# A change to a kernel

A Trainium2 kernel in raw Bass. Each change is traced through the code before it is run; then its result is given, and at the end why.

## The inputs

From the reference program:

~~~python
D_MODEL = 1024
BATCH = 1
SEQ = 512
DEPTH = 1
HEAD_DIM = 64
NSA_HEADS = 8
NSA_KV_HEADS = 2
NSA_REP = NSA_HEADS // NSA_KV_HEADS
CMP_LEN = 32
CMP_STRIDE = 16
CMP_HIDDEN = 256
SLC_LEN = 64
SLC_COUNT = 16
WINDOW = 512
DSA_HEADS = 8
KV_LATENT = 128
IDX_HEADS = 8
IDX_DIM = 64
IDX_TOPK_MAX = 256
N_HEADS_TOTAL = NSA_HEADS + DSA_HEADS
MIX_WIDTH = N_HEADS_TOTAL * HEAD_DIM
N_BUCKETS = 32
BUCKET_EXACT = 16
BUCKET_MAX_DIST = 128
N_EXPERTS = 32
TOP_K = 4
D_EXPERT = D_MODEL
SWIGLU_LIMIT = 7.0
SWIGLU_ALPHA = 1.702
MOE_BLOCK = 128
Q_BLOCK = 128
SLC_Q_BLOCK = 32
FORCE_SCORE = 1e4
LN_EPS = 1e-5
RMS_EPS = 1e-6
DEEPNORM_ALPHA = (2 * DEPTH) ** 0.25
DEEPNORM_BETA = (8 * DEPTH) ** -0.25
IN_COLS = sum(IN_SPLITS)
kernel_name = 'hybrid_nsa_dsa_moe_deepnorm_block'
~~~

The reference program's inputs, by name, type and shape:

~~~text
x: float32 [1, 512, 1024]
c: float32 [1, 1024]
w_ada: float32 [1, 1024, 6144]
b_ada: float32 [1, 6144]
w_in: float32 [1, 1024, 2528]
cmp_k_pos: float32 [1, 32, 64]
cmp_k_w1: float32 [1, 2048, 256]
cmp_k_w2: float32 [1, 256, 64]
cmp_v_pos: float32 [1, 32, 64]
cmp_v_w1: float32 [1, 2048, 256]
cmp_v_w2: float32 [1, 256, 64]
ckv_gain: float32 [1, 128]
kidx_gain: float32 [1, 64]
kidx_bias: float32 [1, 64]
w_uk: float32 [1, 8, 128, 64]
w_uv: float32 [1, 8, 128, 64]
nsa_out_gain: float32 [1, 512]
dsa_out_gain: float32 [1, 512]
rel_bias: float32 [32, 16]
w_out: float32 [1, 1024, 1024]
ln1_gain: float32 [1, 1024]
ln1_bias: float32 [1, 1024]
w_router: float32 [1, 1024, 32]
b_router: float32 [1, 32]
w_gate: float32 [1, 32, 1024, 1024]
b_gate: float32 [1, 32, 1024]
w_up: float32 [1, 32, 1024, 1024]
b_up: float32 [1, 32, 1024]
w_down: float32 [1, 32, 1024, 1024]
b_down: float32 [1, 32, 1024]
ln2_gain: float32 [1, 1024]
ln2_bias: float32 [1, 1024]
~~~

## The kernel

This version passes the check below. Parts that the changes do not touch are left out, as marked.

~~~python
import math
from contextlib import ExitStack
import concourse.bass as bass
import numpy as np
from concourse import mybir
T = 512
D = 1024
P = 128
QT = T // P
KC = D // P
DH = 64
NH = 8
# ... lines 13 to 39 left out
GT = 32
NX = 128
NXL = NX + 4
# ... lines 43 to 45 left out
FIRST_A, FIRST_B = 0, 1
# ... lines 47 to 49 left out
def build_layer(nc, a, out):
    f32, bf16, i32, u32 = mybir.dt.float32, mybir.dt.bfloat16, mybir.dt.int32, mybir.dt.uint32
    ALU, ACT, AX = mybir.AluOpType, mybir.ActivationFunctionType, mybir.AxisListType
    ds = bass.ds
    ctx = ExitStack()
    with ctx:
        def sb(name, shape, dt=f32):
            return ctx.enter_context(nc.sbuf_tensor(name, shape, dt))
        def sem(name):
            return ctx.enter_context(nc.semaphore(name))
        arena = sb("arena", [P, 48, D])
        ring = arena[:, 0:24, :]
        att = arena[:, 24:40, :].rearrange("p a b -> p (a b)")
        hT = arena[:, 40:44, :].rearrange("p a (c t) -> p (a c) t", t=T)
        pa = arena[:, 44:48, :].rearrange("p a b -> p (a b)")
        ringf = ring[:, :, :].rearrange("p a b -> p (a b)")
        hTf = hT[:, :, :].rearrange("p a b -> p (a b)")
        w_in = ringf[:, 0:KC * IN_COLS].rearrange("p (k n) -> p k n", k=KC)
        ada1 = att[:, :].rearrange("p (k n) -> p k n", k=KC)
        def part(first, *shape):
# ... lines 70 to 72 left out
            v = att[:, first:first + n]
# ... lines 74 to 122 left out
        st = small[:, 236:260].rearrange("p (q n) -> p q n", q=QT)
        mv = small[:, 260:268].rearrange("p (q n) -> p q n", q=QT)
        ss4, rs4, rk4 = small[:, 268:272], small[:, 272:276], small[:, 276:280]
        usum, umin = small[:, 280:376], small[:, 376:472]
        rsum = small[:, 472:568]
        max8 = small[:, 568:576]
        cnt, need = small[:, 576:577], small[:, 577:578]
        kin = work.rearrange("p (q n) -> p q n", q=QT)
        w2 = ringf[:, 20224:20480].rearrange("p (s f d) -> p s f d", s=2, f=2)
        wukv = ringf[:, 20480:21504].rearrange("p (s h d) -> p s h d", s=2, h=NH)
        sel_s = ringf[:, 21504:23040].rearrange("p (q t) -> p q t", q=3)
        E_sb = ringf[0:16, 21504:21504 + EW]
        selm = ringf[:, 23040:23808].bitcast(bf16).rearrange("p (q t) -> p q t", q=3)
        ada_bias = ringf[:, 20480:21504].rearrange("p (u n) -> p u n", u=4)
        rst, msq, rtmp = small[:, 580:584], small[:, 584:588], small[:, 588:592]
        ones = ringf[:, 24096:24224]
        cone = ringf[:, 24320:24576].bitcast(bf16)
        banks = ctx.enter_context(nc.psum_tensor("banks", [P, 8, 512], f32))
        bank = [banks[:, n, :] for n in range(8)]
        YB = [(bank[m], bank[n]) for m, n in ((7, 0), (1, 2), (3, 4), (1, 2))]
        XB = [(bank[m], bank[n]) for m, n in ((4, 5), (6, 7), (2, 3), (4, 5))]
        e_d = nc.dram_tensor("bias_by_distance", (16, EW), f32).ap()
        w_out = ringf[:, 8192:16384].rearrange("p (k n) -> p k n", k=KC)
        ada_ring = [ringf[:, n * 4096:(n + 1) * 4096].rearrange("p (k n) -> p k n", k=KC) for n in range(4)]
        ada_half = ada_ring + ada_ring
        rows = [att[:, n * D:(n + 1) * D] for n in (0, 1, 2, 3, 6)]
        g1r, sc2r, sh2r, ln1g, ln1b = rows[0:5]
        ln2g, ln2b = arena[:, 24, :], arena[:, 25, :]
        x1 = xn
        yt = ringf[:, 16384:18432].rearrange("p (u n) -> p u n", u=2)
        h2 = ringf[:, 18432:20480].rearrange("p (u n) -> p u n", u=2)
        h2T = [v.rearrange("p (k t) -> p k t", k=KC) for v in (ringf[:, 20480:21504], hTf[:, 0:1024], hTf[:, 1024:2048], ringf[:, 20480:21504])]
        ada_part = ringf[:, 22016:22784].rearrange("p (u n) -> p u n", u=3)
        w_rt = ringf[:, 23808:24064].rearrange("p (k e) -> p k e", k=KC)
        b_rt = ringf[:, 24064:24096]
        ms = master[:, :, :].rearrange("p a b -> p (a b)")
        cb = cbias[:, :, :].rearrange("p a b -> p (a b)")
        TG = cb[:, 0:198].bitcast(bf16).rearrange("p (q e n) -> p q e n", q=QT, n=3)
        posr = cb[:, 200:332].rearrange("p (q n) -> p q n", q=QT)
        moe_cst = cb[:, 332:365]
        iota4 = moe_cst[:, M_IOTA:M_IOTA + GT].unsqueeze(1).to_broadcast([P, 4, GT])
        TGk = cb[:, 365:377].bitcast(bf16).rearrange("p (q n) -> p q n", q=QT)
        ends_i = cb[:, 445:448].bitcast(i32)
        slot_tok, backv, warm = cb[:, 409:410], cb[:, 410:411], cb[:, 411:412]
        land_i, item_i = ([ms[:, 400 * v + c:400 * v + c + w].bitcast(i32) for v in range(2)] for c, w in ((0, NX + 2), (136, NXL)))
        perm_i, done_i, done7_i, base_i = ([ms[:, 400 * v + c:400 * v + c + NE].bitcast(i32) for v in range(2)] for c in (272, 304, 336, 368))
        G2 = cst[:, 256:512]
        lnst = misc[:, 768:816].rearrange("p (q n) -> p q n", q=QT)
        lnmv = misc[:, 816:824].rearrange("p (q n) -> p q n", q=QT)
        lnr = misc[:, 824:832].rearrange("p (n q) -> p n q", q=QT)
        val = misc[:, 832:840].rearrange("p (n v) -> p n v", v=2)
        held = misc[:, 840:846].rearrange("p (n v) -> p n v", v=2)
        idx_g, idx_s = misc[:, 846:847].bitcast(u32), misc[:, 847:848].bitcast(u32)
        lg, sel, eq4, cum4, ex4 = (ringf[:, 21504 + 128 * n:21632 + 128 * n].rearrange("p (q e) -> p q e", q=QT) for n in range(5))
# ... lines 177 to 182 left out
        kth, parity = tc[:, M_K - M_TIE:M_K - M_TIE + NX], tc[:, M_PAR - M_TIE:M_PAR - M_TIE + NX]
        ecol = tc[:, M_E - M_TIE:M_E - M_TIE + 1]
        steps = ringf[0:NE, 22592:23120].rearrange("p (e k) -> p e k", k=16)
        n33, key = ringf[0:NE, 23120:23153], ringf[0:NE, 23160:23193]
        tA, tB, tC = (ringf[0:NE, 23200 + 32 * n:23232 + 32 * n] for n in range(3))
        ccol = [ringf[0:NE, 23296 + n:23297 + n] for n in range(24)]
        other_row, curve = (ringf[0:NE, 22592 + 64 * n:22624 + 64 * n] for n in range(2))
        gap_row, chosen_row, square_row, rises = (cst[0:NE, 512 + NE * n:544 + NE * n] for n in range(4))
        nearest, taken = misc[0:NE, 800:801], misc[0:NE, 801:802]
        second2, rest2, size2, place2, before2, start2, ending2, order2, start1, moved = (misc[0:NE, 802 + n:803 + n] for n in range(10))
        kth7, parity7 = (banks[0:NE, 7, 128 * n:128 * n + 128] for n in range(2))
        iota7 = banks[:, 7, 352:480]
        place7, part7, ident7 = (banks[0:NE, 7, 256 + NE * n:288 + NE * n] for n in range(3))
        size_row = cb[0:NE, 413:445]
        starts2 = misc[0:NE, 768:800]
        items2 = identb[0:NE, :]
        loads2, diag2 = (cb[0:NE, 377 + 16 * n:393 + 16 * n].bitcast(bf16) for n in range(2))
        cols2, one2 = cb[0:NE, 198:200].bitcast(bf16), cb[0:NE, 412:413].bitcast(bf16)
        trib = identb
        gcl = cst[:, 0:256]
        sig, ucl = (bank[n][:, 0:256] for n in (5, 6))
        yb, xg = (misc[:, 256 * n:256 * n + 256] for n in range(2))
        hTe = misc[:, 512:768].rearrange("p (k t) -> p k t", k=KC)
# ... lines 206 to 213 stand in the diff
        ft = ringf[:, 4096:8192].rearrange("p (q n) -> p q n", q=QT)
        ada_d = nc.dram_tensor("conditioning", (3, D), f32).ap()
        h2_d = nc.dram_tensor("moe_input", (4 * T, D // 4), f32).ap()
        acc_d = nc.dram_tensor("moe_output", (4 * T, D // 4), f32).ap()
        h2_rows = h2_d.rearrange("(t j) n -> t (j n)", j=4)
        acc_rows = acc_d.rearrange("(t j) n -> t (j n)", j=4)
        bias_d = nc.dram_tensor("expert_bias", (4 * NE, 768), f32).ap()
        bias_rows_d = bias_d.rearrange("(e j) n -> e j n", j=4)
        loads = {}
        def loaded(name):
            if name not in loads:
                loads[name] = sem("ld_" + name)
            return loads[name]
        chain_s = {k: sem("own_" + k) for k in ("dve", "act", "pool")}
        s_bias = sem("bias_table_ready")
        s_bias_sb = sem("bias_table_in_sbuf")
        s_silu = sem("silu_ready")
        s_xT = sem("xT_ready")
        s_ada = sem("ada_ready")
        s_adaT = sem("ada_columns_ready")
        s_hT = sem("hT_ready")
        s_proj = sem("proj_done")
        s_pev = [sem("proj_evac_dve"), sem("proj_evac_act")]
# ... lines 237 to 254 left out
        s_isc = sem("index_score_used")
        s_S = sem("logits_done")
        s_ttr = sem("biased_ready")
        s_exp = sem("exp_ready")
        s_nrm = sem("probs_ready")
        s_T = sem("probs_transposed")
        s_Tev = sem("probsT_in_sbuf")
        s_PV = sem("pv_done")
        s_O, s_oev, s_sq = sem("pair_done"), sem("pair_in_sbuf"), sem("squares_ready")
        s_ss, s_rt, s_mix = sem("squares_summed"), sem("inverse_roots_ready"), sem("mix_ready")
        s_rb = sem("inverse_roots_spread")
        s_sel = sem("selection_ready")
        s_gT, s_gTev = sem("gelu_transposed"), sem("geluT_in_sbuf")
        s_cS, s_cSub, s_cExp, s_cN = sem("cmp_logits"), sem("cmp_shifted"), sem("cmp_exp"), sem("cmp_probs")
        s_cT, s_cTev = sem("cmp_T"), sem("cmp_T_in_sbuf")
        s_hTa, s_gsig, s_tab, s_idb = sem("hT_ready_act"), sem("gates_ready"), sem("table_row_ready"), sem("square_bf16_ready")
        s_quart, s_qev = sem("ada_quarters_done"), sem("ada_quarters_in_sbuf")
        s_y, s_yrd = sem("w_out_done"), sem("y_used")
        s_lv, s_lr, s_xh, s_h2, s_h2st = sem("ln_var"), sem("ln_root"), sem("xhat_ready"), sem("h2_ready"), [sem(f"h2_stored{n}") for n in range(2)]
        s_ab, s_x1 = sem("ln_rows_ready"), sem("x1_ready")
        s_rT, s_rTev, s_rl, s_rex, s_rnm = sem("h2_transposed"), sem("h2T_in_sbuf"), sem("router_logits"), sem("router_exp"), sem("router_max")
        s_selb, s_pos, s_tables = sem("selected_ready"), sem("positions_done"), sem("tables_ready")
        s_rows2, s_pos2 = sem("table_rows_ready"), sem("table_products_done")
        s_below = sem("rows_below_down_units_free")
# ... lines 279 to 285 stand in the diff
        s_gu, s_dn = sem("gate_up_slot_used"), sem("down_slot_used")
        s_oh, s_rtm, s_idx = sem("one_hot_ready"), sem("slots_done"), sem("slot_indices_ready")
        s_val, s_ws, s_ix = sem("slot_values_in_turn"), sem("slot_values_moved_on"), sem("scatter_indices_ready")
        s_g, s_sc = sem("gathered"), sem("scattered")
        s_xe = sem("rows_transposed")
        s_a, s_gdr, s_sig, s_urd = sem("gate_up_done"), sem("gate_read"), sem("sigmoid_ready"), sem("up_read")
        s_pr, s_act = sem("gated_ready"), sem("activations_ready")
        s_at, s_c, s_yb = sem("activations_transposed"), sem("down_done"), sem("y_weighted")
        s_al = [sem(f"moe_output{q}_loaded") for q in range(QT)]
        s_fo, s_out = sem("final_ready"), sem("stored")
        s_past, s_dpast = sem("pool_past_waits"), sem("dve_past_waits")
        proj = [(False, q, nat[:, q, :]) for q in range(QT)]
        proj += [(True, QI + P * j, qiT[:, j, :]) for j in range(4)]
        proj += [(True, KCC, kcT), (True, VCC, vcT), (True, KSC, ksT), (True, KWC, kwT)]
        proj += [(True, QN + P * j, qnT[:, j, :]) for j in range(4)]
        proj += [(True, QD + P * j, qdT[:, j, :]) for j in range(4)]
        NPJ = len(proj)
        def w_in_part(col):
            return 0 if col >= NAT else 1 if col >= QI else 4 if col >= QD else 2 if col >= KCC else 3
        def last_step(p):
            return 8 * p + 7 if p < 4 else 4 * p + 19
        def bias_rows(p):
            return (p, p + 4) if p < 4 else (2 * p, 2 * p + 1)
        def half_of(h):
            return slice(h * DH, (h + 1) * DH)
        def index_bank(n):
            return 4 if n % 2 == (n >= 8) else 6
        def pj_scale(i):
            return -0.125 if (i >= 12) else None
        def pj_wait(eng, i):
            if i < 8:
                eng.wait_ge(s_pev[i % 2], i // 2 + 1)
            else:
                eng.wait_ge(s_pev[1], i - 3)
        blocks = ExitStack()
        block = blocks.enter_context(nc.Block())
        @block.sync
        def _(sp):
            def load(name, dst, src):
                sp.dma_start(dst, src).then_inc(loaded(name), 16)
            def row_load(n, src):
                dst = rows[n] if n < 5 else arena[:, 19 + n, :]
                load("rows", dst, src.to_broadcast([P, D]))
            def ada_load(n):
                c0 = (2, 2, 4, 4, 3, 3, 5, 5)[n] * D + (n % 2) * 512
                load(f"ada{n // 2}", ada_half[n], a["w_ada"][0, :, c0:c0 + 512].rearrange("(k p) n -> p k n", p=P))
            load("cst", cst[:, :], a["k_cst"])
            load("tab", onehot, a["k_onehot"])
            load("tab", tab[0:N_BUCKETS, :], a["rel_bias"])
            with nc.allow_non_contiguous_dma(reason="small vectors with features on partitions"):
                load("bada", cT, a["c"].rearrange("b (k p) -> p (b k)", p=P))
                load("bada", badaT, a["b_ada"][:, 0:2 * D].rearrange("b (k p) -> p (b k)", p=P))
            load("x0", xn[:, 0, :], a["x"][0, 0:P, :])
            for part2 in range(4):
                load(f"ada{part2}", ada1[:, 2 * part2:2 * part2 + 2, :],
                     a["w_ada"][0, part2 * 256:(part2 + 1) * 256, 0:2 * D].rearrange("(k p) n -> p k n", p=P))
            for n, (src, dst, w) in enumerate(W_IN_MOVES):
                if n == 4:
                    load("x", xn[:, 1:QT, :], a["x"][0, P:T, :].rearrange("(q p) n -> p q n", p=P))
                load(f"w_in{w_in_part(dst)}", w_in[:, :, dst:dst + w],
                     a["w_in"][0, :, src:src + w].rearrange("(k p) n -> p k n", p=P))
            with nc.allow_non_contiguous_dma(reason="small vectors with features on partitions"):
                for s, n in enumerate(("cmp_k_pos", "cmp_v_pos")):
                    load("small", pos2[:, s, :], a[n][0].rearrange("(l p2) d -> (p2 d) l", p2=2))
                load("small", ckvg, a["ckv_gain"].rearrange("a p -> p a"))
                for half in range(2):
                    hs = slice(half * DH, (half + 1) * DH)
                    load("small", kig[hs], a["kidx_gain"].rearrange("a p -> p a"))
                    load("small", kib[hs], a["kidx_bias"].rearrange("a p -> p a"))
# ... lines 355 to 379 left out
            for s, src in enumerate((kcT, vcT)):
                for g in range(NG):
                    for lp in range(2):
                        sp.dma_start(X[lp * DH:(lp + 1) * DH, s, g, 0:T - 1],
                                     src[g * DH:(g + 1) * DH, lp:T - 1 + lp]).then_inc(s_X, 16)
            sp.wait_ge(s_proj, 12)
            for m in range(2):
                load("w1", w1[1][:, :, m, :], a["cmp_v_w1"][0].rearrange("(k m p) f -> p m k f", m=2, p=P)[:, m])
            sp.wait_ge(s_proj, NPJ)
            sp.wait_ge(s_cmp, 1)
            for n in range(4):
                ada_load(n)
            for n, c in enumerate((2, 4, 3, 5)):
                for j in range(4):
                    c0 = c * D + 256 * j
                    load("ada_bias", ada_bias[32 * j:32 * j + 32, n, :], a["b_ada"][:, c0:c0 + 256].to_broadcast([32, 256]))
            sp.wait_ge(s_sel, 3)
            load("w_rt", w_rt, a["w_router"][0].rearrange("(k p) n -> p k n", p=P))
            load("w_rt", b_rt, a["b_router"].to_broadcast([P, NE]))
            masters_after(0)
            sp.wait_ge(s_quart, 2)
            ada_load(4)
            ada_load(5)
            masters_after(1)
            sp.wait_ge(s_quart, 3)
            ada_load(6)
            ada_load(7)
# ... lines 407 to 418 stand in the diff
                sp.dma_start(arena[:, rows2, :], src).then_inc(s_wd[q] if ready is None else ready, 16)
            def bias_load(sem_, c0, c1, e, b):
                dst = brow[1:P:GT, b, c0:c1]
                if type(b) is not int:
                    dst = dst.rearrange("p a n -> p (a n)")
# ... lines 424 to 432 stand in the diff
            load("w_out", w_out[:, 4:8, :], a["w_out"][0, 512:1024, :].rearrange("(k p) n -> p k n", p=P))
            masters_after(3)
            sp.wait_ge(s_qev, 4)
            load("ada_d", ada_d.rearrange("u (j n) -> j u n", j=4), ada_part[0:P:32, :, :])
            sp.wait_ge(s_O, 4)
            for n, name in enumerate(("b_gate", "b_up", "b_down")):
                load("b_exp", bias_d[:, 256 * n:256 * n + 256], a[name][0].rearrange("e (j n) -> (e j) n", j=4))
            sp.wait_ge(loaded("ada_d"), 16)
            for n in range(3):
                row_load(n, ada_d[n:n + 1, :])
            row_load(3, a["ln1_gain"])
            row_load(4, a["ln1_bias"])
            masters_after(4)
            masters_after(5)
            sp.wait_ge(s_T, NS)
            load("x", x1, a["x"].rearrange("b (q p) n -> p (b q) n", p=P))
# ... lines 449 to 461 stand in the diff
                sp.wait_ge(s_x1, q + 1)
                sp.dma_start(acc_rows[q * P:(q + 1) * P, :], x1[:, q, :]).then_inc(s_zst, 16)
            rows_out(0)
            rows_out(1)
            rows_out(2)
            sp.wait_ge(s_idb, 2)
            load("cst", moe_cst, a["k_moe"][:, 0:M_TIE])
# ... lines 469 to 483 stand in the diff
            bias_load(s_bd, 512, 768, eB, 1)
            for n in range(2):
                sp.wait_ge(s_h2st[n], 32)
            sp.wait_ge(s_rT, QT)
            for q in (0, 1):
                down_load(q, eA, 0)
            for q in (0, 1):
                down_load(q, eB, 24, s_wdb)
            sp.wait_ge(s_zst, 16 * QT)
            for q in (2, 3):
                down_load(q, eB, 24, s_wdb)
            sp.wait_ge(s_below, 1)
            for q in (2, 3):
                down_load(q, eA, 0)
            sp.wait_ge(s_wdb, 64)
            for q in range(4):
                sp.wait_ge(s_wd[q], 16)
                sp.sem_inc(s_wd[q], 16)
            sp.wait_ge(s_tables, 1)
            n_items = sp.value_load(ends_i[0:1, 0:1], min_val=NE, max_val=NX)
            def reload(x, v):
                e = ds(sp.value_load(perm_i[v][0:1, ds(x, 1)], min_val=0, max_val=NE - 1), 1)
                done = sp.value_load(done_i[v][0:1, ds(x, 1)], min_val=1, max_val=NX)
                done7 = sp.value_load(done7_i[v][0:1, ds(x, 1)], min_val=7, max_val=7 * NX)
                b = sp.value_load(base_i[v][0:1, ds(x, 1)], min_val=0, max_val=1)
                first = b * 24
# ... lines 510 to 523 stand in the diff
                for q in range(4):
                    if q == 3:
                        sp.wait_ge(s_c, done + 1)
                    elif q:
                        sp.wait_ge(s_dn, done * 3 + q)
                    sp.wait_ge(s_wd[q], x * 16)
                    down_load(q, e, first)
            with sp.Fori(2, CHOSEN_FIRST + 2) as x:
                reload(x, 0)
            sp.wait_ge(s_tables, 2)
            with sp.Fori(CHOSEN_FIRST + 2, NE) as x:
                reload(x, 1)
            sp.wait_ge(s_gu, n_items * 7)
            row_load(5, a["ln2_gain"])
            row_load(6, a["ln2_bias"])
            sp.wait_ge(s_sc, n_items * 16 + 32)
            for q in range(QT):
                sp.dma_start(acc[:, q, :], acc_rows[q * P:(q + 1) * P, :]).then_inc(s_al[q], 16)
            for q in range(QT):
                sp.wait_ge(s_fo, q + 1)
                sp.dma_start(out[0, q * P:(q + 1) * P, :], ft[:, q, :]).then_inc(s_out, 16)
            sp.wait_ge(s_out, 16 * QT)
        @block.gpsimd
        def _(pool):
# ... lines 548 to 564 left out
            def link(ins):
                own[0] += 1
                ins.then_inc(chain_s["pool"], 1)
                pool.wait_ge(chain_s["pool"], own[0])
            def squares(p):
                pool.wait_ge(s_oev, p + 1)
                n, first = p // 4, p % 4 == 0
                own_sq = sqs[n] if first else sq[:, 2 * n + 1, :]
                if first:
# ... lines 574 to 587 left out
            pool.wait_ge(loaded("rows"), 80)
# ... lines 589 to 606 left out
            def gather(ready, free):
                pool.wait_ge(s_idx, ready)
                if free is not None:
# ... lines 610 to 618 left out
            def scatter(moved, weighted, landed):
                pool.wait_ge(s_ix, moved)
                pool.wait_ge(s_yb, weighted)
                pool.wait_ge(s_sc, landed)
# ... lines 623 to 637 left out
            n_items = pool.value_load(ends_i[0:1, 0:1], min_val=NE, max_val=NX)
# ... lines 639 to 646 left out
        def _(pe):
# ... lines 648 to 658 left out
            def x_transposes(q):
                for k in range(KC):
# ... lines 661 to 665 left out
            for k in range(KC):
                if k % 2 == 0:
                    pe.wait_ge(loaded(f"ada{k // 2}"), 16)
                for c in range(4):
                    last = nc.tensor.matmul(bank[7][32 * c:32 * c + 32, :], siluc[:, k:k + 1].to_broadcast([P, 32]),
                                            ada1[:, k, c * 512:(c + 1) * 512], start=(k == 0), stop=(k == KC - 1))
# ... lines 672 to 745 left out
            for i, (tr, where, _dst) in enumerate(proj):
# ... lines 747 to 762 left out
                for k in range(KC):
                    if not tr:
                        last = nc.tensor.matmul(b[:, 0:NATW], hT[:, k, where * P:(where + 1) * P],
                                                w_in[:, k, NAT:NAT + NATW], start=(k == 0), stop=(k == KC - 1))
                        continue
                    last = nc.tensor.matmul(b[:, :], w_in[:, k, where:where + P], hT[:, k, :], start=(k == 0), stop=(k == KC - 1))
# ... lines 769 to 779 left out
            def quarters_part(i, m):
# ... lines 781 to 783 left out
                for k in (2 * m, 2 * m + 1):
                    for j in range(4):
                        last = nc.tensor.matmul(bank[7][32 * j:32 * j + 32, 0:256], siluc[:, k:k + 1].to_broadcast([P, 32]),
                                                ada_half[2 * i + j // 2][:, k, (j % 2) * 256:(j % 2 + 1) * 256],
                                                start=(k == 0), stop=(k == KC - 1))
# ... lines 789 to 810 left out
            def mixed(q, n, k0, k1):
                for k in range(k0, k1):
                    pe.wait_ge(s_mix, k + 1 if k >= 4 else 4)
                    last = nc.tensor.matmul(YB[q][n][:, :], mixT[:, k, q * P:(q + 1) * P], w_out[:, k, n * 512:(n + 1) * 512],
                                            start=(k == 0), stop=(k == KC - 1))
                if k1 == KC:
# ... lines 817 to 836 left out
            def logits(s):
# ... lines 838 to 840 left out
                if s == 32 and masked is False:
# ... lines 842 to 864 left out
            def outputs(s):
# ... lines 866 to 882 left out
                if p < 4 and s == last_step(p):
                    pe.wait_ge(s_cTev, 2)
                    rows32 = slice(CP * p, CP * p + CP)
# ... lines 886 to 905 left out
            for n in range(2):
                mixed(0, n, 4, KC)
            mixed(1, 1, 0, 4)
            for n in range(2):
                mixed(1, n, 4, KC)
            def router_transposes(q):
# ... lines 912 to 915 left out
                for k in range(KC):
                    last = nc.tensor.transpose(bank[b + k // 4][:, (k % 4) * P:(k % 4 + 1) * P], h2[:, q % 2, k * P:(k + 1) * P], ident)
                last.then_inc(s_rT, 1)
            def router_logits(q):
                pe.wait_ge(s_rTev, 2 * q + 2)
                for k in range(KC):
                    last = nc.tensor.matmul(bank[7 if q < 3 else 0][:, q * NE:(q + 1) * NE], h2T[q][:, k, :], w_rt[:, k, :], start=(k == 0), stop=(k == KC - 1))
                last.then_inc(s_rl, 1)
            for n in range(2):
                mixed(2, n, 0, KC)
            pe.wait_ge(s_yrd, 2)
            mixed(3, 0, 0, KC)
# ... lines 928 to 930 left out
            mixed(3, 1, 0, KC)
# ... lines 932 to 946 left out
            for q in range(QT):
                nc.tensor.matmul(bank[6][0:NE, 0:NE], cone[:, 0:NE], selb[:, q, :], start=(q == 0), stop=(q == QT - 1))
            for q in range(QT):
                last = nc.tensor.matmul(bank[6][0:NE, NE:NE + 1], selb[:, q, :], cone[:, 0:1], start=(q == 0), stop=(q == QT - 1))
            last.then_inc(s_pos, 1)
            for n in range(4):
                last = nc.tensor.matmul(bank[n][:, :], cone[:, 0:P], cone[:, :], start=True, stop=True)
            last.then_inc(s_open, 1)
            def slots():
                for q in range(QT):
                    last = nc.tensor.matmul(bank[4][:, 0:6], OH[:, q, :], TGk[:, q, :], start=(q == 0), stop=(q == QT - 1))
                last.then_inc(s_rtm, 1)
            pe.wait_ge(s_selb, 3)
            for q in range(QT):
                last = nc.tensor.matmul(bank[4][:, 0:3], OH[:, q, :], TGk[:, q, 0:3], start=(q == 0), stop=(q == QT - 1))
            last.then_inc(s_pos, 1)
            pe.wait_ge(s_oh, 1)
            for q in range(QT):
                last = nc.tensor.matmul(bank[4][:, 3:6], OH[:, q, :], TGk[:, q, 3:6], start=(q == 0), stop=(q == QT - 1))
            last.then_inc(s_rtm, 1)
            def strip(j):
                return slice(GT * j, GT * j + GT)
            def quarter(j):
                return slice(256 * j, 256 * j + 256)
# ... lines 971 to 980 stand in the diff
                pe.wait_ge(s_wd[q], landed)
                for c in range(2):
                    for j in range(4):
                        last = nc.tensor.matmul(bank[2 * b + 1][strip(j), 0:256], actT[:, q, c, :], DN(b, q, c)[:, quarter(j)],
                                                start=False, stop=(q == 3 and c == 1), skip_group_check=True)
                last.then_inc(s_c if q == 3 else s_dn, 1)
            def down_begins(b, landed, ready):
                pe.wait_ge(s_at, ready)
                pe.wait_ge(s_db, ready)
                for q in (0, 1):
                    down(b, q, landed)
            pe.sem_inc(s_gu, 6)
            pe.sem_inc(s_dn, 2)
            pe.wait_ge(s_oh, 2)
            pe.wait_ge(s_idx, 1)
            slots()
            pe.wait_ge(loaded("cst"), 48)
            pe.wait_ge(s_gb, 1)
            pe.wait_ge(s_xe, 1)
            for k in range(KC):
                gate_up(0, k, 64 if k >= 4 else 32)
            def land(m, v):
                return pe.value_load(land_i[v][0:1, ds(m, 1)], min_val=0, max_val=NE - 1)
            def table_products(v):
# ... lines 1005 to 1015 left out
            def gate_up_begins(b, m, at):
                pe.wait_ge(s_gb, m + 1)
                pe.wait_ge(s_xe, m + 1)
                for k in range(6):
                    gate_up(b, k, at * 32 + 32)
            def second_half(b, m, at, at1):
                down_begins(1 - b, at1 * 16 + 16, m)
                for k in (6, 7):
                    gate_up(b, k, at * 32 + 32)
# ... lines 1025 to 1040 left out
            n_items = pe.value_load(ends_i[0:1, 0:1], min_val=NE, max_val=NX)
            n_pairs = pe.value_load(ends_i[0:1, 1:2], min_val=NE // 2, max_val=NX // 2)
# ... lines 1043 to 1069 left out
        def _(act):
# ... lines 1071 to 1075 left out
            for q in range(QT):
                act.wait_ge(s_xT, q + 1)
                for k in range(4, KC):
                    nc.scalar.activation(hT[:, k, q * P:(q + 1) * P], XB[q][1][:, (k - 4) * P:(k - 3) * P], ACT.Identity, bias=adaT[:, k:k + 1],
                                         scale=adaT[:, 8 + k:9 + k]).then_inc(s_hTa, 1)
            def projected(i):
                act.wait_ge(s_proj, i + 1)
                dst = proj[i][2]
                src = bank[i % 4][:, 0:dst.shape[-1]]
                sc = pj_scale(i)
                nc.scalar.activation(dst, src, ACT.Copy, scale=1.0 if sc is None else sc).then_inc(s_pev[1], 1)
# ... lines 1087 to 1195 left out
            n_items = act.value_load(ends_i[0:1, 0:1], min_val=NE, max_val=NX)
# ... lines 1197 to 1201 left out
            def link(ins):
                own[0] += 1
                ins.then_inc(chain_s["act"], 1)
                act.wait_ge(chain_s["act"], own[0])
# ... lines 1206 to 1218 left out
        def _(dve):
            own = [0]
            def link(ins):
                own[0] += 1
                ins.then_inc(chain_s["dve"], 1)
                dve.wait_ge(chain_s["dve"], own[0])
# ... lines 1225 to 1249 left out
            for i in range(0, 8, 2):
                dve.wait_ge(s_proj, i + 1)
                dst = proj[i][2]
                src = bank[i % 4][:, 0:dst.shape[-1]]
                nc.vector.tensor_copy(dst, src).then_inc(s_pev[0], 1)
# ... lines 1255 to 1400 left out
            def scaled(n, first, end):
                dve.wait_ge(s_rb, n + 1)
                for k in range(4 * n + first, 4 * n + end):
# ... lines 1404 to 1437 left out
            def statistics(src, q):
                for half in range(2):
                    last = nc.vector.bn_stats(lnst[:, q, half * 6:(half + 1) * 6], src[:, half * 512:(half + 1) * 512])
# ... lines 1441 to 1443 left out
            def choices():
                dve.wait_ge(s_rl, 3)
                qs, n = slice(0, 3), 3
# ... lines 1447 to 1475 left out
            dve.wait_ge(loaded("rows"), 80)
            for q in range(QT):
# ... lines 1478 to 1490 left out
                for half in range(2):
                    hs = slice(half * 512, (half + 1) * 512)
# ... lines 1493 to 1510 left out
            def rows_transposed(landed):
                dve.wait_ge(s_g, landed)
                nc.vector.transpose(hTe, xg.rearrange("p (t k) -> p k t", k=KC)).then_inc(s_xe, 1)
# ... lines 1514 to 1540 left out
            def scatter_indices(moved, landed):
                dve.wait_ge(s_ws, moved)
                dve.wait_ge(s_sc, landed)
# ... lines 1544 to 1548 left out
            def gate_up_bias(b, landed, read):
                dve.wait_ge(s_bg, landed)
# ... lines 1551 to 1553 left out
            def down_bias(b, landed, read):
                dve.wait_ge(s_bd, landed)
# ... lines 1556 to 1558 left out
            def load_of(m, v):
                return dve.value_load(land_i[v][0:1, ds(m, 1)], min_val=0, max_val=NE - 1) * 16 + 16
            def expert_of(m, v):
                return ds(dve.value_load(item_i[v][0:1, ds(m, 1)], min_val=0, max_val=NE), 1)
# ... lines 1563 to 1583 left out
            first = slice(FIRST_A, FIRST_A + 1)
            one_hot_rows(first).then_inc(s_selb, 1)
# ... lines 1586 to 1598 left out
            one_hot_weights(first)
# ... lines 1600 to 1605 left out
            one_hot(slice(FIRST_B, FIRST_B + 1))
            moved_on(1, 1, 2, 2)
            gate_up_bias(1, 32, 0)
            (rank, cum, total, inA1, sumA, gap, fill, inA, turn, second, place, nA, rest, nB, pairs, kcol, ends_at, passed) = ccol[0:18]
            n_row, key_row, key_col, n_col = n33[:, 0:NE], key[:, 0:NE], key[:, NE:NE + 1], n33[:, NE:NE + 1]
            def total_where(mask, dst):
                link(nc.vector.tensor_tensor_reduce(out=tC, in0=mask, in1=n_row, scale=1.0, scalar=0.0,
                                                    op0=ALU.mult, op1=ALU.add, accum_out=dst))
            def row_of(col, dst):
                link(nc.vector.transpose(dst, col.to_broadcast([NE, NE])))
# ... lines 1616 to 1618 left out
            def body_front(b, m, here, landed, bias_landed):
# ... lines 1620 to 1625 left out
                if type(m) is not int or m != 2:
# ... lines 1627 to 1635 left out
            def body_back(m, landed, v=1):
                if type(m) is int and m == 2:
# ... lines 1638 to 1640 left out
                if type(m) is int and m == 9:
                    tables_kept(1)
                if type(m) is int and m == 0:
                    one_hot(slice(FIRST_B, FIRST_B + 1))
                elif type(m) is not int or m > 1:
                    one_hot(expert_of(m + 3, v))
                scatter_indices(m + 3, landed)
            def switching_curve():
                nc.vector.tensor_scalar(kcol, ecol, NE + 1.0, None, ALU.add)
                link(nc.vector.scalar_tensor_tensor(ends_at, cum, RATE, rank, ALU.mult, ALU.subtract))
                link(nc.vector.scalar_tensor_tensor(ends_at, second, 1e3, ends_at, ALU.mult, ALU.add))
                link(nc.vector.tensor_scalar(ends_at, ends_at, LEAD - RATE / 2 - AFTER, None, ALU.add))
                row_of(ends_at, curve)
# ... lines 1654 to 1656 left out
                row_of(passed, curve)
# ... lines 1658 to 1680 left out
                link(nc.vector.tensor_scalar(part7, square_row, place2, None, ALU.is_lt))
                link(nc.vector.tensor_tensor_reduce(out=part7, in0=part7, in1=size_row, scale=1.0, scalar=0.0,
                                                    op0=ALU.mult, op1=ALU.add, accum_out=before2))
                link(nc.vector.scalar_tensor_tensor(start2, before2, 2.0, rest2, ALU.mult, ALU.add))
                nc.vector.tensor_tensor(moved, start2, start1, ALU.subtract)
                link(nc.vector.transpose(starts2, start2.to_broadcast([NE, NE])))
                link(nc.vector.scalar_tensor_tensor(ending2, size2, 2.0, start2, ALU.mult, ALU.add))
                nc.vector.tensor_scalar(items2, kth7, start2, None, ALU.is_ge)
                link(nc.vector.tensor_scalar(part7, starts2, start2, 0.0, ALU.is_lt, ALU.add, accum_out=order2))
                nc.vector.tensor_scalar(diag2, ident7, moved, None, ALU.mult)
                nc.vector.tensor_scalar(loads2, kth7[:, 0:NE], order2, None, ALU.is_equal)
                link(nc.vector.scalar_tensor_tensor(items2, kth7, ending2, items2, ALU.is_lt, ALU.mult))
                nc.vector.tensor_copy(cols2[:, 1:2], order2)
                nc.vector.tensor_scalar(cols2[:, 2:3], start2, -1.0, None, ALU.add)
                nc.vector.tensor_copy(start1, start2)
                nc.vector.scalar_tensor_tensor(items2, parity7, second2, items2, ALU.is_equal, ALU.mult).then_inc(s_rows2, 1)
            def tables_kept(v):
                dve.wait_ge(s_pos2, v + 1)
                starts, items, lands = bank[4][:, 32:64], bank[4][0:1, 64:64 + NX], bank[4][0:1, 192:192 + NX]
                experts, before_it, streams = (bank[4][0:1, 320 + NE * n:352 + NE * n] for n in range(3))
                nc.vector.memset(item_i[v][0:1, NX:NXL], NE)
                nc.vector.memset(land_i[v][0:1, NX:NX + 2], 0)
                nc.vector.tensor_scalar(item_i[v][0:1, 0:NX], items, float(NE), None, ALU.add)
                nc.vector.tensor_scalar(perm_i[v][0:1, :], experts, float(NE), None, ALU.add)
                nc.vector.tensor_copy(land_i[v][0:1, 0:NX], lands)
                nc.vector.tensor_scalar(done_i[v][0:1, :], before_it, 0.0, None, ALU.max)
                nc.vector.tensor_scalar(done7_i[v][0:1, :], before_it, 0.0, 7.0, ALU.max, ALU.mult)
                nc.vector.tensor_copy(base_i[v][0:1, :], streams)
                nc.vector.scalar_tensor_tensor(posr[:, :, 0:NE], starts.unsqueeze(1).to_broadcast([P, QT, NE]), 16.0, posr[:, :, 0:NE],
                                               ALU.mult, ALU.add).then_inc(s_tables, 1)
                dve.wait_ge(s_tables, v + 1)
            link(nc.vector.tensor_tensor(steps, bank[6][0:NE, 0:NE + 1].unsqueeze(2).to_broadcast([NE, NE + 1, 16]),
                                         thr.unsqueeze(1).to_broadcast([NE, NE + 1, 16]), ALU.is_gt))
            link(nc.vector.tensor_reduce(n33, steps, AX.X, ALU.add))
            link(nc.vector.tensor_tensor(n33, n33, key, ALU.max))
            rows_transposed(16)
            slot_values(2, 3)
            one_hot(first)
            nc.vector.tensor_reduce(total, n_row, AX.X, ALU.add)
            link(nc.vector.scalar_tensor_tensor(key, n33, float(NE), tie, ALU.mult, ALU.add))
            nc.vector.tensor_scalar(tB, key_row, key_col, 0.0, ALU.is_gt, ALU.add, accum_out=rank)
            link(nc.vector.tensor_scalar(tA, key_row, key_col, None, ALU.is_ge))
            total_where(tA, cum)
            link(nc.vector.tensor_scalar(inA1, cum, 2.0, total, ALU.mult, ALU.is_le))
            row_of(inA1, tA)
            total_where(tA, sumA)
            link(nc.vector.scalar_tensor_tensor(gap, total, 0.5, sumA, ALU.mult, ALU.subtract))
            link(nc.vector.tensor_scalar(fill, rank, gap, float(NE - 1), ALU.add, ALU.is_ge))
            link(nc.vector.scalar_tensor_tensor(fill, rank, NE - 1.5, fill, ALU.is_lt, ALU.mult))
            link(nc.vector.tensor_tensor(inA, inA1, fill, ALU.max))
            nc.vector.tensor_scalar(turn, rank, -2.0, 128.0, ALU.mult, ALU.add)
            link(nc.vector.tensor_scalar(second, inA, -1.0, 1.0, ALU.mult, ALU.add))
            link(nc.vector.scalar_tensor_tensor(place, turn, second, rank, ALU.mult, ALU.add))
            row_of(place, tA)
# ... lines 1735 to 1737 left out
            nc.vector.tensor_copy(second2, second)
            nc.vector.tensor_copy(cols2[:, 0:1], ecol)
            nc.vector.tensor_copy(cols2[:, 3:4], second)
# ... lines 1741 to 1746 left out
            nc.vector.tensor_tensor(rest2, rest, second, ALU.mult)
# ... lines 1748 to 1778 left out
            n_items = dve.value_load(ends_i[0:1, 0:1], min_val=NE, max_val=NX)
            n_pairs = dve.value_load(ends_i[0:1, 1:2], min_val=NE // 2, max_val=NX // 2)
# ... lines 1781 to 1787 left out
            dve.wait_ge(loaded("rows"), 112)
            for q in range(QT):
# ... lines 1790 to 1795 left out
                link(nc.vector.scalar_tensor_tensor(t, acc[:, q, :], lnmv[:, q, 0:1], ln2g, ALU.add if q else ALU.subtract, ALU.mult))
                nc.vector.scalar_tensor_tensor(t, t, lnr[:, 1, q:q + 1], ln2b, ALU.mult, ALU.add).then_inc(s_fo, 1)
        blocks.close()
def constants():
# ... lines 1800 to 1825 left out
    moe[:, M_K:M_K + NX] = np.arange(NX)
    moe[:, M_PAR:M_PAR + NX] = np.arange(NX) % 2
# ... lines 1828 to 1842 left out
~~~

## The check

Each version is built for the chip and then run in the instruction-level simulator with its race detector on. The run must end, and the outputs must be finite and agree with the reference within bounds. A version can fail by a data race, a semaphore race, a deadlock, NaN or inf, wrong values, a read of memory that it has not written, or a refusal by the build. The simulator fills memory that was never written with NaN and refuses most reads of bytes that still belong to an earlier tile. The race detector takes semaphore waits and drains, with what follows from them, as order. Queue order serves between TensorE's matmuls and transposes, except in the row-tile case below; on another engine it does not order a compute instruction's write after an earlier compute instruction's read, whatever the distance. It also counts as data races, when nothing orders them, two engines on one PSUM bank and 32-partition quadrant, reads included; two matmuls from different row tiles of one tiling mode into one bank and quadrant; and two Pool instructions in which different Q7 cores both read or both write the same 16 partitions, the cores being counted from each operand's start partition. A wait on an engine's compute instruction covers its earlier compute instructions. Most reads of SBUF or PSUM bytes last written under another tensor's name are refused, padding included.

## Change 1, to the kernel above

~~~diff
--- before.py
+++ after.py
@@ -206,8 +206,6 @@
         brow = ms[:, 0:1536].rearrange("p (b n) -> p b n", b=2)
         actT = ms[:, 1536:1792].rearrange("p (q c t) -> p q c t", q=4, c=2)
         OH = ms[:, 1792:2048].bitcast(bf16).rearrange("p (q n) -> p q n", q=QT)
-        def GU(b, k, m):
-            return arena[:, 24 * b + 2 * k + m, :]
         def DN(b, q, c):
             return arena[:, 24 * b + 16 + 2 * q + c, :]
         acc = ringf[:, 0:4096].rearrange("p (q n) -> p q n", q=QT)
@@ -279,7 +277,7 @@
         s_zero, s_zst = sem("zero_ready"), sem("moe_output_begun")
         s_gb, s_db = sem("gate_up_bias_in_bank"), sem("down_bias_in_bank")
         s_free, s_open = sem("ring_part_free"), sem("expert_banks_open")
-        s_wg = [sem(f"gate_up{k}_loaded") for k in range(KC)]
+        s_wg = [sem(f"gate_up_pair{i}_loaded") for i in range(KC // 2)]
         s_wd = [sem(f"down{q}_loaded") for q in range(4)]
         s_wdb = sem("second_down_loaded")
         s_bg, s_bd = sem("gate_up_bias_loaded"), sem("down_bias_loaded")
@@ -407,12 +405,10 @@
             masters_after(2)
             def row_of(first, n):
                 return first + n if type(first) is int else ds(first + n, 1)
-            def gate_up_load(k, e, first, m):
-                dst = arena[:, row_of(first, 2 * k + m), :]
-                if type(first) is not int:
-                    dst = dst.rearrange("p a n -> p (a n)")
-                src = a["w_up" if m else "w_gate"][0, e].rearrange("a (p k) n -> k p (a n)", k=KC)[k]
-                sp.dma_start(dst, src).then_inc(s_wg[k], 16)
+            def gate_up_load(i, e, first, m):
+                rows2 = slice(first + 4 * i + 2 * m, first + 4 * i + 2 * m + 2) if type(first) is int else ds(first + (4 * i + 2 * m), 2)
+                src = a["w_up" if m else "w_gate"][0, e].rearrange("a (p i k) n -> i p (a k) n", i=KC // 2, k=2)[i]
+                sp.dma_start(arena[:, rows2, :], src).then_inc(s_wg[i], 16)
             def down_load(q, e, first, ready=None):
                 rows2 = slice(first + 16 + 2 * q, first + 18 + 2 * q) if type(first) is int else ds(first + (16 + 2 * q), 2)
                 src = a["w_down"][0, e].rearrange("a (p q c) n -> q p (a c) n", q=4, c=2)[q]
@@ -424,9 +420,9 @@
                 sp.dma_start(dst, bias_rows_d[e, :, c0:c1].rearrange("a j n -> (a j) n")).then_inc(sem_, 16)
             eA, eB = slice(FIRST_A, FIRST_A + 1), slice(FIRST_B, FIRST_B + 1)
             sp.wait_ge(s_quart, 4)
-            for k in range(4):
+            for i in range(2):
                 for m in range(2):
-                    gate_up_load(k, eA, 0, m)
+                    gate_up_load(i, eA, 0, m)
             sp.wait_ge(s_quart, 5)
             for g in range(NG):
                 load("w_out", w_out[half_of(g), 0:4, :], a["w_out"][0, 256 * g:256 * g + 256, :].rearrange("(j d) n -> d j n", d=DH))
@@ -449,13 +445,13 @@
             sp.wait_ge(s_PV, NS)
             sp.wait_ge(s_ss, 2)
             sp.wait_ge(loaded("b_exp"), 48)
-            def second(k):
-                if k < 4:
-                    sp.wait_ge(s_wg[k], 32)
+            def second(i):
+                if i < 2:
+                    sp.wait_ge(s_wg[i], 32)
                 for m in range(2):
-                    gate_up_load(k, eB, 24, m)
-            for k in (2, 4, 5, 6, 7):
-                second(k)
+                    gate_up_load(i, eB, 24, m)
+            for i in (2, 3):
+                second(i)
             def rows_out(q):
                 sp.wait_ge(s_h2, q + 1)
                 sp.dma_start(h2_rows[q * P:(q + 1) * P, :], h2[:, q % 2, :]).then_inc(s_h2st[q % 2], 16)
@@ -469,15 +465,15 @@
             load("cst", tc, a["k_moe"][0:NE, M_TIE:M_W])
             sp.wait_ge(s_mix, 8)
             sp.wait_ge(s_free, 1)
-            for k in range(4, KC):
-                sp.wait_ge(s_wg[k], 32)
+            for i in range(2, KC // 2):
+                sp.wait_ge(s_wg[i], 32)
                 for m in range(2):
-                    gate_up_load(k, eA, 0, m)
+                    gate_up_load(i, eA, 0, m)
             bias_load(s_bg, 0, 512, eA, 0)
             bias_load(s_bd, 512, 768, eA, 0)
             rows_out(3)
-            for k in (0, 1, 3):
-                second(k)
+            for i in range(2):
+                second(i)
             sp.wait_ge(s_bg, 16)
             sp.wait_ge(s_bd, 16)
             bias_load(s_bg, 0, 512, eB, 1)
@@ -510,14 +506,14 @@
                 sp.wait_ge(s_bg, x * 16)
                 sp.wait_ge(s_gu, done7)
                 bias_load(s_bg, 0, 512, e, ds(b, 1))
-                for k in range(KC):
-                    if k == KC - 1:
+                for i in range(KC // 2):
+                    if i == KC // 2 - 1:
                         sp.wait_ge(s_a, done)
-                    elif k:
-                        sp.wait_ge(s_gu, done7 + k)
-                    sp.wait_ge(s_wg[k], x * 32)
+                    else:
+                        sp.wait_ge(s_gu, done7 + (2 * i + 1))
+                    sp.wait_ge(s_wg[i], x * 32)
                     for m in range(2):
-                        gate_up_load(k, e, first, m)
+                        gate_up_load(i, e, first, m)
                 sp.wait_ge(s_dn, done * 3)
                 sp.wait_ge(s_bd, x * 16)
                 bias_load(s_bd, 512, 768, e, ds(b, 1))
@@ -971,10 +967,12 @@
             def two(v):
                 return v.rearrange("p (m n) -> p m n", m=2)
             def gate_up(b, k, landed):
-                pe.wait_ge(s_wg[k], landed)
+                if k % 2 == 0:
+                    pe.wait_ge(s_wg[k // 2], landed)
+                pair = arena[:, 24 * b + 4 * (k // 2):24 * b + 4 * (k // 2) + 4, :].rearrange("p (m r) n -> p m r n", m=2)
                 for j in range(4):
                     last = nc.tensor.matmul(two(bank[2 * b][strip(j), :]), hTe[:, k, :],
-                                            arena[:, 24 * b + 2 * k:24 * b + 2 * k + 2, quarter(j)],
+                                            pair[:, :, k % 2, quarter(j)],
                                             start=False, stop=(k == KC - 1), skip_group_check=True)
                 last.then_inc(s_a if k == KC - 1 else s_gu, 1)
             def down(b, q, landed):
~~~

### Trace

1. The hunks, in order.
 - The helper `GU` goes.
 - `s_wg` shrinks from eight semaphores, one per k, to four, one per pair i = k//2.
 - `gate_up_load(i, e, first, m)` now moves two rows per DMA into arena rows first+4i+2m and the next. Before, k had rows first+2k+m.
 - The first load of expert A runs i = 0, 1 in place of k = 0..3.
 - `second` runs for i = 2, 3 early and i = 0, 1 late. Before, it was k = 2, 4..7 early and 0, 1, 3 late.
 - A's upper half loads for i = 2, 3.
 - `reload` waits per pair on `s_gu`, and on `s_a` for the last pair.
 - `gate_up` waits at even k only and reads through a four-row view `pair`.

2. Do source and destination match the reader? Source row is 8p+2i+kk under `(p i k)` with i=4, k=2, so the global k is 2i+kk. Destination row is 4i+2m+kk. The reader takes rows 24b+4(k//2) to +3, split `(m r)`, with r = k%2, which is row 4i+2m+r. For k=5, m=1 that is 4·2+2+1 = 11: the load i=2, m=1 writes rows 10 and 11, and its second row is k=5. The mapping agrees.

3. Are the operands legal? `pair[:, :, k % 2, quarter(j)]` is [128, 2, 256] with steps 2048 and 1, and dim 0 is still the partition. The output `two(bank[2 * b][strip(j), :])` is [32, 2, 256], 512 fp32, one bank. The DMA destination is [128, 2, 1024] and the source `p (a k) n` with a=1 is [128, 2, 1024]; `down_load` uses the same form with a register `first`. Shapes agree.

4. Semaphore counts. Each pair gets two DMAs of 16, so 32 per expert, as before per k.
 - i=0, 1: A brings 32; `second` waits for 32; B brings 64.
 - i=2, 3: B brings 32 first; A's load waits for 32; then 64.
 - The first item waits `64 if k >= 4 else 32`: k=0 waits `s_wg[0]` at 32, k=4 waits `s_wg[2]` at 64, where A is the second load.
 - B's first item with `at` = 1 waits 64.
 - In `reload`, x=2 waits 64 and a middle x=10 waits 320, so the previous pair of DMAs has always fully landed before the next starts. No partial count can meet a wait.

5. Odd k has no wait of its own. `gate_up` is called with `range(KC)`, `range(6)` and `(6, 7)`, so the even member always precedes on the same sequencer with the same `landed`. The even wait is for both m halves, which hold both k rows. That is enough.

6. Where the starting loads land. Early B pairs 2, 3 fill rows 24+8 to 24+15 = 32..39, the rows k=4..7 had. Rows 28, 29, once loaded early for k=2, now come late with 30, 31, and 30 holds `ln1b` (`rows` index 6). Late loading of 24..31 follows `rows_out(3)`, as k=0, 1, 3 did. A's rows 0..7 and 8..15 are the same sets behind the same waits. Nothing is brought forward.

7. Does `reload` overwrite a row still being read? `pe.sem_inc(s_gu, 6)` gives an offset of 6, and each item adds 7, for k=0..6. `s_gu >= done7` = 7·done therefore means 6+7(done−1)+1: k=0 of item done−1 is finished. Pair 0 waits done7+1, k=1 finished; pair 1 waits +3, k=3; pair 2 waits +5, k=5; pair 3 waits `s_a` at done, k=7 finished, which also covers k=6. Each wait names the later member of its pair. Closed by `sp.wait_ge(s_gu, done7 + (2 * i + 1))`.

8. Can those later waits make a cycle? Pair i waits only for reads of an earlier item; the next expert's `gate_up` waits on that load. SP's last gate/up wait is `s_a` as before, and the PE reaches k=7 of the old item without needing the reload of that buffer. No cycle appears.

9. Other users of the arena's B rows relied on the old layout? After the loops:
 `sp.wait_ge(s_gu, n_items * 7)`
 `row_load(5, a["ln2_gain"])`
 `row_load(6, a["ln2_bias"])`
`row_load` uses `arena[:, 19 + n, :]`: rows 24 and 25. By step 7's count, `s_gu` = 7·n_items means that only k=0 of the last item is finished.
 - Old layout: rows 24 and 25 were k=0, m=0 and m=1 of stream b=1. The wait fitted exactly.
 - New layout: i=0, m=0 fills rows 24 and 25 with gate rows k=0 and k=1. Row 25 is read by `gate_up(1, 1, ...)`; up for k=0 is in row 26.

10. Is row 25 still protected by something else? SP has no other wait between the reload loops and `row_load(6)`; the `s_sc` wait comes afterwards. `reload` waits concern earlier items. The PE's k=1 matmul raises `s_gu` to 7·n_items+1, which SP does not wait for, and the PE does not wait for the `rows` loads. So with the last item on b=1, the DMA writing row 25 and the four k=1 matmuls reading it are unordered.

11. Is the last item on b=1? Item 0 is A with b=0, item 1 is B with b=1, and streams alternate. An even `n_items` ends on b=1. The computation of `ends_i` is left out, so the parity is not printed. The old wait, tight on k=0 of the last item, is what a final b=1 item calls for. With an odd count the last b=1 item would be n_items−2, fully covered.

12. The final `acc` (rows 0..3) loads follow `s_sc` at n_items·16+32, past every item's scatter, so A's rows are safe. Uses of `GU` or `s_wg` in the omitted lines cannot be judged.

13. Weighing: the layout, counts and reload order hold. The one fault is the untouched `s_gu` wait for rows 24 and 25: row 25 now belongs to k=1, one step beyond what that wait covers. The race detector needs no bad timing to see it, only a last item in stream B. Overwritten gate weights would be a later symptom. A data race is forecast.

Verdict before the run: it fails with a data race (chance of passing: 14 in 100).

### Result

The version failed with a data race.

~~~text
RaceCondition: Single-core race (core 0)
WRITE(arena) without proper synchronization with prior op READ(arena) which is PE instruction #6792, but this WRITE is only synchronized with PE instructions through #6791. The current op is SDMA packets on HWDGE queue of SP (qSPDynamicHW) engines 0,1,2,3,4,5,6,7,8,9,10,11,12,13,14,15 (#568 on engine 0).
Prior Instruction I-3692 :  PE Matmult out=[dt.float32@banks_set+1024:[[4096, 32], [1, 512]]] in=[dt.float32@arena_set+25600:[[49152, 128], [2048, 2], [1, 256]], dt.float32@misc_set+544:[[848, 128], [1, 32]]] start_tensor_calc=False stop_tensor_calc=False tile_size=(128, 32) tile_position=(0, 0) 
Current Instruction I-776 :  SP DMACopy out=[dt.float32@arena_set+25600:[[49152, 128], [1, 1024]]] in=[dt.float32@in_ln2_bias_set:[[0, 128], [1, 1024]]] queue=qSPDynamicHW mode=Copy oob_is_err=True cce_op=AluOpType.bypass single_packet=False ant_dge_precooked=True  update:S[ld_rows]+=16
~~~

## Trying a fix

Steps 7, 9 and 10 found this. The SP write is `row_load(6, a["ln2_bias"])` at offset 25600, row 25. PE #6792 is the first k=1 matmul: `misc_set+544` is `hTe[:, 1, :]`, rows 25 and 27. The wait reaches #6791, so it must count one higher.

~~~diff
--- before.py
+++ after.py
@@ -530,5 +530,5 @@
             with sp.Fori(CHOSEN_FIRST + 2, NE) as x:
                 reload(x, 1)
-            sp.wait_ge(s_gu, n_items * 7)
+            sp.wait_ge(s_gu, n_items * 7 + 1)
             row_load(5, a["ln2_gain"])
             row_load(6, a["ln2_bias"])
~~~

With the offset 6, k=1 of the last item brings `s_gu` to 6 + 7(n_items − 1) + 2 = 7·n_items + 1, so both k=0 and k=1 are read before rows 24 and 25 are written. The final total is 7·n_items + 6, so the wait is reachable, and those matmuls need no `rows` load. Later increments follow the counted ones on the PE. The remaining risk is a second fault in left-out lines. Chance of passing: 91 in 100.

The patched version passed the check.

The pass confirms that the reported pair is now ordered and that nothing else was flagged; the patched version was not run on a chip. It cures the fault and keeps the pair layout. The raised wait also holds back `row_load(5, a["ln2_gain"])`, though row 24 is read only by k = 0. That load could stay behind the old count, with the higher one placed just before `row_load(6, ...)`, a split that was not run.

## Why change 1 failed

A buffer row may be overwritten only once its last read is ordered before the write, here by a wait whose count covers that read. The code decides this: the order of the PE's increments of `s_gu` says which k a count proves. Before the change, rows 24 and 25 were both rows of k = 0, so the count of 7·`n_items` protected both.

A chip would be exposed too: the Trainium skill's architecture page calls unsynchronized concurrent access to the same memory a real hazard. Whether the DMA would land early enough to spoil weights was not run.

The trace in hindsight. The forecast was right. Step 9 decided it, with step 10 finding no other wait in between.

One small slip in step 6: "30 holds `ln1b` (`rows` index 6)". Row 30 is right, but `ln1b` is `rows[4]`; 6 is the block of `att`.

Step 11 left the parity of `n_items` open and assumed that "streams alternate". With the wait's count, the message shows that the last item ran in stream 1, since the flagged read directly follows the last one covered; it does not give the value of `n_items`. Steps 8 and 12 also lean on loop bodies and semaphore increments that are left out; the patched version, with this layout, passed.

To carry over. When a change regroups which rows of a buffer each step reads, recheck that what orders every other writer of those rows still covers their last reads, including end-of-kernel reuse in lines the diff leaves alone.
